# A change to a kernel

A Trainium2 kernel in raw Bass. Each change is traced through the code before it is run; then its result is given, and at the end why.

## The inputs

From the reference program:

~~~python
D_MODEL = 1024
BATCH = 1
SEQ = 1024
DEPTH = 1
HEAD_DIM = 64
ATTN_WIDTH = D_MODEL // 2
CONV_WIDTH = D_MODEL - ATTN_WIDTH
N_Q_HEADS = ATTN_WIDTH // HEAD_DIM
N_KV_HEADS = 2
GQA_GROUP = N_Q_HEADS // N_KV_HEADS
KV_WIDTH = N_KV_HEADS * HEAD_DIM
WINDOW = 128
BLOCK = 128
ROT_DIM = HEAD_DIM // 4
ROPE_THETA = 500000.0
CONV_W = 3
D_FF = 2816
N_MOD = 9
LN_EPS = 1e-5
DN_ALPHA = (2.0 * DEPTH) ** 0.25
DN_BETA = (8.0 * DEPTH) ** -0.25
IN_WIDTH = ATTN_WIDTH + 2 * KV_WIDTH + 3 * CONV_WIDTH
kernel_name = "hybrid_swa_sink_shortconv_macaron_deepnorm_adaln"
_drawn_inputs = setup_inputs
def setup_inputs(seed: int = 0) -> dict:
    key = jax.random.key(seed)
    ks = jax.random.split(key, 20)
    nrm = lambda k, shape, s: jax.random.normal(k, shape, jnp.float32) * s
    L, D = DEPTH, D_MODEL
    x = jax.random.normal(ks[0], (BATCH, SEQ, D), jnp.float32)
    c = jax.random.normal(ks[1], (BATCH, D), jnp.float32)
    offsets = jax.random.randint(ks[2], (BATCH, 1), 0, 1024, dtype=jnp.int32)
    positions = offsets + jnp.arange(SEQ, dtype=jnp.int32)[None, :]
    return {
        "x": x,
        "c": c,
        "positions": positions,
        "w_ada": nrm(ks[3], (L, D, N_MOD * D), 0.1 * D ** -0.5),
        "b_ada": nrm(ks[4], (L, N_MOD * D), 0.01),
        "ffn1_w_gate_up": nrm(ks[5], (L, D, 2 * D_FF), D ** -0.5),
        "ffn1_w_down": nrm(ks[6], (L, D_FF, D), DN_BETA * D_FF ** -0.5),
        "ln1_g": 1.0 + nrm(ks[7], (L, D), 0.02),
        "ln1_b": nrm(ks[8], (L, D), 0.02),
        "w_in": nrm(ks[9], (L, D, IN_WIDTH), D ** -0.5),
        "conv_w": nrm(ks[10], (L, CONV_W, CONV_WIDTH), CONV_W ** -0.5),
        "attn_sinks": nrm(ks[11], (L, N_Q_HEADS), 1.0),
        "w_out": nrm(ks[12], (L, D, D), DN_BETA * D ** -0.5),
        "ln2_g": 1.0 + nrm(ks[13], (L, D), 0.02),
        "ln2_b": nrm(ks[14], (L, D), 0.02),
        "ffn2_w_gate_up": nrm(ks[15], (L, D, 2 * D_FF), D ** -0.5),
        "ffn2_w_down": nrm(ks[16], (L, D_FF, D), DN_BETA * D_FF ** -0.5),
        "ln3_g": 1.0 + nrm(ks[17], (L, D), 0.02),
        "ln3_b": nrm(ks[18], (L, D), 0.02),
    }
def setup_inputs(seed=0):
    import zlib
    import numpy as np
    out = dict(_drawn_inputs(seed))
    spreads = {}
    factors = {'b_ada': 5.093,
     'attn_sinks': 8.0,
     'ln2_g': 2.714,
     'ln2_b': 2.839,
     'ln3_g': 2.878,
     'ln3_b': 2.903}
    for name, (base, spread) in spreads.items():
        noise = np.random.default_rng([zlib.crc32(name.encode()), seed]).standard_normal(out[name].shape)
        drawn = base * np.exp(spread * noise) if base else spread * noise
        out[name] = __import__('jax').numpy.asarray(drawn.astype(out[name].dtype))
    for name, factor in factors.items():
        out[name] = (out[name] * factor).astype(out[name].dtype)
    return out
~~~

## The kernel

This version passes the check below. Parts that the changes do not touch are left out, as marked.

~~~python
from contextlib import ExitStack
import numpy as np
import concourse.bass as bass
import concourse.mybir as mybir
from concourse.alu_op_type import AluOpType as ALU
F32 = mybir.dt.float32
F32R = mybir.dt.float32r
I32 = mybir.dt.int32
ACT = mybir.ActivationFunctionType
AXX = mybir.AxisListType.X
P = 128
D = 1024
SEQ = 1024
KT = D // P
TT = SEQ // P
HALF = 512
D_FF = 2816
FC = D_FF // (2 * P)
HEAD_DIM = 64
N_HEADS = 8
PAIRS = N_HEADS // 2
# ... lines 22 to 35 left out
STRIPS_BEFORE = STRIPS - FC
PI = float(np.pi)
UNITS_FFN = 4 * FC
MIX0 = UNITS_FFN
FFN2_0 = MIX0 + 2 + 4 * PAIRS
CHUNK_MIX = FC
CHUNK_FFN2 = FC + PAIRS
PROD_MIX = 2 * FC
# ... lines 44 to 58 left out
def unit(base, c, k):
    return base + 4 * c + k, base // 2 + 2 * c + k // 2, k % 2
# ... lines 61 to 63 left out
def build(nc, t, out):
    with ExitStack() as ctx:
        def sb(name, shape, dt=F32):
            return ctx.enter_context(nc.sbuf_tensor(name, shape, dt))
        def sem(name):
            return ctx.enter_context(nc.semaphore(name))
# ... lines 70 to 108 left out
        ps_unit = [ctx.enter_context(nc.psum_tensor(f"ps_unit{i}", [P, 2, HALF], F32)) for i in range(2)]
        ps_down = [ctx.enter_context(nc.psum_tensor(f"ps_down{i}", [P, 2, HALF], F32)) for i in range(2)]
        ps_mod = ps_down[1][:, 0, 0:4]
        ps_score = ps_down[0]
        ps_probsT = ps_down[1][:, 0, :].rearrange("p (k h q) -> p k h q", k=2, h=2)
        ps_attn = ps_down[1][:, 1, :]
# ... lines 115 to 127 left out
        s_mod = sem("mod_ready")
# ... lines 129 to 135 left out
        s_unit = sem("unit_done")
        s_uhalf = sem("last_units_first_half_done")
        s_silu = sem("silu_first_half_ready")
        s_pfree = [sem(f"unit_psum_read{i}") for i in range(2)]
# ... lines 140 to 147 left out
        s_y = sem("y_added")
# ... lines 149 to 154 left out
        s_ev = sem("h_affine_done")
# ... lines 156 to 177 left out
        s_rs = sem("rope_steps")
        s_rope = sem("rope_done")
        s_vT = sem("v_transposed")
        s_v = sem("v_ready")
        s_conv = sem("conv_steps")
        s_sc = sem("scores_ready")
        s_sm = sem("softmax_steps")
        s_msk = sem("scores_masked")
        s_max = sem("maximum_ready")
        s_exp = sem("exponentials_ready")
        s_p = sem("probs_ready")
        s_pT = sem("probs_transposed")
        s_pTc = sem("probsT_copied")
        s_pv = sem("values_summed")
        s_ahi = sem("attention_hi")
        s_ow = sem("out_affine_loaded")
        s_og = sem("out_gained")
        s_ogp = sem("out_gained_gpsimd")
        s_oa = sem("out_rows_ready_gpsimd")
        s_on = sem("out_rows_ready_vector")
        s_out = sem("out_stored")
        const_loads = ((const_rows[COL_C:COL_LN, :], t["c"].rearrange("a (r n) -> (a r) n", n=P)),
                       (ident[:], t["ident"][:, :]),
                       (const_rows[8:16, :], t["ln1_g"].rearrange("(r n) -> r n", n=P)),
                       (const_rows[16:24, :], t["ln1_b"].rearrange("(r n) -> r n", n=P)),
                       (const_rows[24:32, :], t["ln2_g"].rearrange("(r n) -> r n", n=P)),
                       (const_rows[32:40, :], t["ln2_b"].rearrange("(r n) -> r n", n=P)),
                       (const_rows[COL_BADA:COL_CONV, :], t["b_ada"].rearrange("(r n) -> r n", n=P)),
                       (const_rows[COL_CONV:N_COLS, :], t["conv_w"].rearrange("a (r n) -> (a r) n", n=P)))
        w_gu = [t["ffn1_w_gate_up"], t["ffn2_w_gate_up"]]
        w_dn = [t["ffn1_w_down"], t["ffn2_w_down"]]
# ... lines 209 to 215 stand in the diff
                eng.wait_ge(s_hp, on_gpsimd)
            else:
                eng.wait_ge(s_h, n + 1 - on_gpsimd)
        def await_stage_h(eng, stage):
            eng.wait_ge(s_hp, POOL_TILES * (stage + 1))
            eng.wait_ge(s_h, (2 * KT - POOL_TILES) * (stage + 1))
        def strip_part(n, i):
            if isinstance(n, int) and n in early_strips:
                return early_strips[n][i].rearrange("p a (b n) -> p (a b) n", n=HALF)
            return strip[:, 4 * i:4 * i + 4, :]
        def acc_of(n):
            return strip_acc[n % 2 if isinstance(n, int) and n < STRIPS_BEFORE else 1]
        @block.sync
        def _(sp):
            def wait_place(sem_, value):
                if not isinstance(value, int):
                    value = sp.to_reg(value)
                    sp.wait_ge(s_sink, 16)
                sp.wait_ge(sem_, value)
            def load_strip(n):
                for i in range(2):
                    if isinstance(n, int) and n <= 3:
                        free = None if n < 3 else 4 + 4 * i
                    else:
                        free = sp.snap(8 * n - 4 + 4 * i)
                    src = t["w_ada"][HALF * i:HALF * (i + 1), bass.ds(HALF * n, HALF)]
                    if free is not None:
                        wait_place(s_acc, free)
                    loaded = s_strip_early[n] if isinstance(n, int) and n in early_strips else s_strip
                    sp.dma_start(strip_part(n, i), src.rearrange("(k p) n -> p k n", p=P)
                                 ).then_inc(loaded[i], 16)
            def unit_columns(n, c, k):
                if isinstance(n, int) and MIX0 <= n < FFN2_0:
# ... lines 249 to 251 left out
                    elif n == MIX0 + 2:
                        col = ATTN_W + KV_W
                    elif n == MIX0 + 1 or kind == 3:
# ... lines 255 to 269 left out
            def load_unit(n, c, k):
                pieces = list(unit_columns(n, c, k))
                if not (isinstance(n, int) and n < 2):
# ... lines 273 to 275 left out
            def load_down(q, i, src0, src1):
                free = None if isinstance(q, int) and q == 0 else sp.snap(2 * q + i - 1)
                srcs = [w[bass.ds(r, 64), :] for w, r in (src0, src1)]
                if free is not None:
                    wait_place(s_dlo, free)
                for m, src in enumerate(srcs):
                    sp.dma_start(raw_down[64 * m:64 * m + 64, i, :], src).then_inc(s_rawd[i], 16)
            def load_down_ffn(f, c):
                q = (0, CHUNK_FFN2)[f] + c
# ... lines 285 to 290 left out
            def ffn_body(f, c, strip_n=None):
                base = (0, FFN2_0)[f]
# ... lines 293 to 299 left out
            def load_x(half):
                for n in range(4 * half, 4 * half + 4):
                    sp.dma_start(y[:, n, :], t["x"][P * n:P * n + P, :]).then_inc(s_x[half], 16)
# ... lines 303 to 327 left out
            with sp.Fori(1, FC - 1) as c:
# ... lines 329 to 360 left out
            load_unit(FFN2_0, (1, 0), 0)
            load_unit(FFN2_0 + 1, (1, 0), 1)
# ... lines 363 to 368 left out
            load_unit(FFN2_0 + 2, (1, 0), 2)
            load_unit(FFN2_0 + 3, (1, 0), 3)
            ffn_body(1, 0)
            with sp.Fori(1, FC - 1) as c:
# ... lines 373 to 381 left out
        def _(pe):
            def three(ps, st_hi, st_lo, mv_hi, mv_lo, first, last):
                n = len(ps)
                for i in range(n):
                    pe.matmul(ps[i], st_hi, mv_hi[i], start=first, stop=False)
                for i in range(n):
                    pe.matmul(ps[i], st_hi, mv_lo[i], start=False, stop=False)
                for i in range(n):
                    mm = pe.matmul(ps[i], st_lo, mv_hi[i], start=False, stop=last)
                return mm
            def halves(x):
                return [x[:, HALF * i:HALF * (i + 1)] for i in range(2)]
            def unit_kstep(par, k, parts=(0, 1)):
                w = slice(P * k, P * k + P)
                ps = [ps_unit[par][:, i, :] for i in parts]
                hi = [halves(h_hi[:, k, :])[i] for i in parts]
                lo = [halves(h_lo[:, k, :])[i] for i in parts]
                return three(ps, wu_hi[:, par, w], wu_lo[:, par, w], hi, lo, k == 0, k == KT - 1)
            def begin_unit(u):
                n, before, par = u
                pe.wait_ge(s_wlo, n + 1)
                if not (isinstance(before, int) and before == 0):
                    pe.wait_ge(s_pfree[par], before)
            def run_unit(u, beside=()):
                begin_unit(u)
                for k in range(KT):
                    mm = unit_kstep(u[2], k)
                    if k == KT - 1:
                        mm.then_inc(s_unit, 1)
                    if k < len(beside) and beside[k]:
                        beside[k]()
            def down_part(q, n, i, mods=None):
                if n == 0:
                    pe.wait_ge(s_dlo, 2 * q + i + 1)
                if n % 4 == 0:
                    pe.wait_ge(s_act[i], 2 * q + n // 4 + 1)
                if i == 0 and n == 1 and isinstance(q, int) and CHUNK_MIX <= q < CHUNK_FFN2:
                    pe.wait_ge(s_act[0], 2 * q + 2)
                if i == 0 and not (isinstance(q, int) and q == 0 and n < 2):
                    pe.wait_ge(s_y, 8 * q + n - 1)
                if i == 0 and n == 1 and mods is not None:
                    pe.wait_ge(s_mod, mods)
                ps = [ps_down[n % 2][:, m, :] for m in range(2)]
                tok = slice(P * n, P * n + P)
                return three(ps, act_hi[:, i, tok], act_lo[:, i, tok], halves(wd_hi[:, i, :]),
                             halves(wd_lo[:, i, :]), i == 0, i == 1)
            def down_all(q, tiles=range(TT), mods=None, late=False):
                tiles = list(tiles)
                if late:
                    for n in tiles[:2]:
                        down_part(q, n, 0, mods)
                    for n in tiles[:2]:
                        down_part(q, n, 1).then_inc(s_down, 1)
                    tiles = tiles[2:]
                for n in tiles:
                    down_part(q, n, 0, mods)
                    down_part(q, n, 1).then_inc(s_down, 1)
            def transpose_rows(stage, half, d):
                if stage == 0:
                    pe.wait_ge(s_x[half], 64)
# ... lines 442 to 483 stand in the diff
                transpose_rows(stage, 0, 1)
                down_all(q, (TT - 1,))
            def sum_strip(n, q=0):
                pe.wait_ge(s_acc, 8 * n + 8)
                if not isinstance(n, int) or n > 0:
                    pe.wait_ge(s_mod, n)
                if not isinstance(q, int) or q > 0:
                    pe.wait_ge(s_y, 8 * q)
                for i in range(4):
                    mm = pe.matmul(ps_mod[:, i:i + 1], acc_of(n)[:, P * i:P * i + P], ones[:, 0:1],
                                   start=True, stop=True)
                mm.then_inc(s_modmm, 1)
            def spread_gate(stage, q):
                pe.wait_ge(s_diag, stage + 1)
                if q > 0:
                    pe.wait_ge(s_y, 8 * q)
                for d in range(KT):
                    mm = pe.matmul(ps_down[0][:, d // 4, P * (d % 4):P * (d % 4) + P], ones[:],
                                   diag[:, P * d:P * d + P], start=True, stop=True)
# ... lines 503 to 509 stand in the diff
                if late_sum:
                    down_all(q0 + c, mods=strip_n)
                    sum_strip(strip_n, q0 + c + 1)
                    return
                if strip_n is not None:
                    sum_strip(strip_n, q0 + c)
                down_all(q0 + c, mods=None if strip_n is None else strip_n + 1)
            def last_chunk(f):
                base, q = ((0, FC - 1), (FFN2_0, CHUNK_FFN2 + FC - 1))[f]
                run_unit(unit(base, FC - 1, 1))
                for g in range(2):
                    for kind in (2, 3):
                        u = unit(base, FC - 1, kind)
                        if g == 0:
                            begin_unit(u)
                        for k in range(KT):
                            mm = unit_kstep(u[2], k, (g,))
                            if k == KT - 1:
                                mm.then_inc((s_uhalf, s_unit)[g], 1)
                            if f == 0 and kind == 2 and g == 0 and k == KT - 2:
                                sum_strip(STRIPS - 1, q)
                            if f == 0 and kind == 3 and g == 1 and k >= KT - 3:
                                transpose_rows(1, 0, k - (KT - 3))
                    if g == 0 or f == 1:
                        down_all(q, range(4 * g, 4 * g + 4), STRIPS if f == 0 else None, late=True)
                    else:
                        turns = iter(range(3, KT))
                        for i in range(2):
                            for n in (4, 5):
                                mm = down_part(q, n, i)
                                if i == 1:
                                    mm.then_inc(s_down, 1)
                                transpose_rows(1, 0, next(turns))
                        down_all(q, (6,))
                        transpose_rows(1, 0, next(turns))
                        down_all(q, (7,))
            pe.wait_ge(s_const, 16 * len(const_loads))
            pe.transpose(ps_unit[0][:, 0, 0:N_COLS], const_rows, ident[0:N_COLS, 0:N_COLS]
                         ).then_inc(s_colsT, 1)
            pe.wait_ge(s_ones, 16 * 3)
            for n in range(4):
                sum_strip(n)
# ... lines 552 to 566 stand in the diff
            pe.wait_ge(s_gate, 2)
            for b in range(TT):
                mm = pe.transpose(ps_down[0][:, b // 4, P * (b % 4):P * (b % 4) + P],
                                  sg[:, P * b:P * b + P], ident[:])
            mm.then_inc(s_vT, 1)
            def score(j, b):
                n = TT * j + b
                if b == 0:
                    pe.wait_ge(s_rope, 2 + j)
                    pe.wait_ge(s_v, 1)
                    pe.wait_ge(s_y, 8 * (CHUNK_MIX + j))
                if n >= 1:
                    pe.wait_ge(s_msk, n)
                k0 = P * (b - 1) if b else 0
                for h in range(2):
                    r = slice(64 * h, 64 * h + 64)
                    o0 = 256 * (b % 2)
                    mm = pe.matmul(ps_score[:, h, o0 + (0 if b else P):o0 + 256], q_t[r, P * b:P * b + P],
                                   k_t[r, k0:P * b + P], start=True, stop=True)
                mm.then_inc(s_sc, 1)
            def turn_probs(j, b):
                n = TT * j + b
                pe.wait_ge(s_p, n + 1)
                if n >= 1:
                    pe.wait_ge(s_pTc, n)
                for k in range(0 if b else 1, 2):
                    for h in range(2):
                        mm = pe.transpose(ps_probsT[:, k, h, :], scores[:, b % 2, h, P * k:P * k + P],
                                          ident[:])
                mm.then_inc(s_pT, 1)
            def values(j, b):
                n = TT * j + b
                pe.wait_ge(s_pTc, n + 1)
                if b % 4 == 0 and n >= 4:
                    pe.wait_ge(s_act[0], 2 * CHUNK_MIX + n // 4)
                for h in range(2):
                    for k in range(0 if b else 1, 2):
                        mm = pe.matmul(ps_attn[64 * h:64 * h + 64, P * (b % 4):P * (b % 4) + P],
                                       v_blk[:, b - 1 + k, 64 * h:64 * h + 64], probsT[:, b % 2, k, h, :],
                                       start=k == (0 if b else 1), stop=k == 1)
                mm.then_inc(s_pv, 1)
            for j in range(PAIRS):
                steps = [None] * 32
                for b in range(TT):
                    steps[3 * b] = lambda b=b: score(j, b)
                    steps[3 * b + 4] = lambda b=b: turn_probs(j, b)
                    steps[3 * b + 5] = lambda b=b: values(j, b)
                run_unit(unit(MIX0, j, 3), steps[0:8])
                run_unit(unit(MIX0, j, 4), steps[8:16])
                run_unit(unit(MIX0, j, 5), steps[16:24])
                if j + 1 < PAIRS:
                    run_unit(unit(MIX0, j, 6), steps[24:32])
                    down_all(CHUNK_MIX + j)
                else:
                    for s in steps[24:32]:
# ... lines 622 to 628 stand in the diff
            last_chunk(1)
        @block.scalar
        def _(act):
            def split_unit(u):
                n, before, par = u
                act.wait_ge(s_rawu[par], 32 * before + 32)
                if not (isinstance(n, int) and n < 2):
                    act.wait_ge(s_unit, n - 1)
                act.activation(wu_hi[:, par, :], raw_unit[:, par, :], ACT.Copy).then_inc(s_whi, 1)
            def split_down(q):
                for i in range(2):
                    act.wait_ge(s_dgate, 2 * q + i + 1)
                    if not (isinstance(q, int) and q == 0):
                        act.wait_ge(s_down, 8 * q)
                    act.activation(wd_hi[:, i, :], raw_down[:, i, :], ACT.Copy).then_inc(s_dhi, 1)
            def silu_gate(u):
                n, before, par = u
                act.wait_ge(s_unit, n + 1)
                if not (isinstance(before, int) and before == 0):
                    act.wait_ge(s_pfree[1], before)
                act.activation(sg, flat(ps_unit[par]), ACT.Silu).then_inc(s_pfree[par], 1)
            def h_taken(stage):
                await_stage_h(act, stage)
            def product_hi(m, i, q, u, halves=(0, 1)):
                for g in halves:
                    if g == 0:
                        act.wait_ge(s_prod, m + 1)
                        if not (isinstance(q, int) and q == 0):
                            act.wait_ge(s_down, 8 * q)
                    else:
                        act.wait_ge(s_pfree[1], u[1] + 1)
                    at = slice(HALF * g, HALF * g + HALF)
                    act.activation(act_hi[:, i, at], prod[:, at], ACT.Copy).then_inc(s_phi, 1)
            def h_out(stage, half, d):
                n = 16 * stage + 8 * half + d
                act.wait_ge(s_tr, n + 1)
                act.wait_ge(s_aff, stage + 1)
                if n >= 4:
                    await_h(act, n - 4)
                act.activation(h_tmp[n % 4], rows_psum(n), ACT.Identity,
                               bias=affine[:, stage, 1, d:d + 1], scale=affine[:, stage, 0, d:d + 1]
                               ).then_inc(s_ev, 1)
# ... lines 671 to 681 left out
            def last_silu(f, g):
                n, before, par = unit((0, FFN2_0)[f], FC - 1, 2)
                if g == 0:
                    act.wait_ge(s_uhalf, 2 * f + 1)
                    act.wait_ge(s_pfree[1], before)
                else:
                    act.wait_ge(s_unit, n + 1)
                at = slice(HALF * g, HALF * g + HALF)
                act.activation(sg[:, at], ps_unit[par][:, g, :], ACT.Silu).then_inc((s_silu, s_pfree[par])[g], 1)
# ... lines 691 to 699 left out
            def last_chunk(f):
                base, q, m = ((0, FC - 1, PROD_MIX - 1), (FFN2_0, CHUNK_FFN2 + FC - 1, PROD_FFN2 + 2 * FC - 1))[f]
                ln = 2 * f
                rows = OUT_POOL if f else None
                split_unit(unit(base, FC - 1, 2))
                split_unit(unit(base, FC - 1, 3))
                product_hi(m - 1, 0, q, unit(base, FC - 1, 1))
                split_down(q)
                last_silu(f, 0)
                if f == 0:
                    rope_sines()
                product_hi(m, 1, q, unit(base, FC - 1, 3), (0,))
                deviation(ln, 0)
                for n in range(4):
                    if n < 3:
                        deviation(ln, n + 1)
                    else:
                        last_silu(f, 1)
                    if rows is None or n in rows:
                        normalise(ln, n)
                if f == 0:
                    split_unit(unit(base, FC, 0))
                    act.wait_ge(s_rdram, 48)
                    for d in range(3):
                        h_out(1, 0, d)
                product_hi(m, 1, q, unit(base, FC - 1, 3), (1,))
                if f:
                    normalise_tiles(ln, range(4, TT), rows)
                    return
                h_out(1, 0, 3)
                h_out(1, 0, 4)
                h_out(1, 0, 5)
                deviation(ln, 4)
                h_out(1, 0, 6)
                for n in range(4, TT):
                    if n == 5:
# ... lines 736 to 742 stand in the diff
                    h_out(1, 1, d)
            def ffn_body(f, c, gate=None):
                base, q0, m0 = ((0, 0, 0), (FFN2_0, CHUNK_FFN2, PROD_FFN2))[f]
                split_unit(unit(base, c, 2))
                split_unit(unit(base, c, 3))
                product_hi(m0 + 2 * c, 0, q0 + c, unit(base, c, 1))
                silu_gate(unit(base, c, 2))
                split_unit(unit(base, c, 4))
                if gate == 0:
                    product_hi(m0 + 2 * c + 1, 1, q0 + c, unit(base, c, 3))
                    gate_out(gate)
                    split_unit(unit(base, c, 5))
                    split_down(q0 + c)
                else:
                    if gate is not None:
                        gate_out(gate)
                    split_down(q0 + c)
                    split_unit(unit(base, c, 5))
                    product_hi(m0 + 2 * c + 1, 1, q0 + c, unit(base, c, 3))
                silu_gate(unit(base, c, 4))
            def gate_out(stage):
                act.wait_ge(s_gatemm, stage + 1)
                q = (0, CHUNK_MIX, CHUNK_FFN2)[stage]
                if q:
                    act.wait_ge(s_dgate, 2 * q)
                act.activation(gate_row, flat(ps_down[0]), ACT.Copy).then_inc(s_gate, 1)
            def rope_sines():
                act.wait_ge(s_rt, ROPE_STEPS)
                act.activation(rope_w[:, 2, :], rope_w[:, 2, :], ACT.Sin).then_inc(s_sin, 1)
                act.activation(rope_w[:, 3, :], rope_w[:, 3, :], ACT.Sin).then_inc(s_sin, 1)
            for dst, src in const_loads[1::2]:
                act.dma_start(dst, src).then_inc(s_const, 16)
# ... lines 775 to 779 left out
            split_unit(unit(0, 0, 0))
            for d in range(KT):
                h_out(0, 0, d)
            split_unit(unit(0, 0, 1))
# ... lines 784 to 788 left out
            with act.Fori(1, FC - 1) as c:
                ffn_body(0, c)
            last_chunk(0)
            def copy_out(dst, u):
                n, before, par = u
                act.wait_ge(s_unit, n + 1)
                act.activation(dst, flat(ps_unit[par]), ACT.Copy).then_inc(s_pfree[par], 1)
# ... lines 796 to 802 left out
            split_unit(unit(MIX0, 0, 2))
            h_taken(1)
            copy_out(k_t, unit(MIX0, 0, 0))
            act.wait_ge(s_pfree[0], MIX0 // 2 + 1)
            swap_rotary(k_t, 0)
            split_unit(unit(MIX0, 0, 3))
            copy_out(q_t, unit(MIX0, 0, 1))
            act.wait_ge(s_pfree[1], MIX0 // 2 + 1)
# ... lines 811 to 814 left out
            act.activation(v_tok, flat(ps_down[0]), ACT.Copy).then_inc(s_v, 1)
# ... lines 816 to 836 left out
            split_unit(unit(MIX0, 0, 4))
            for j in range(PAIRS):
# ... lines 839 to 849 left out
                split_unit(unit(MIX0, j, 5))
# ... lines 851 to 854 left out
                split_unit(unit(MIX0, j, 6) if not last else unit(FFN2_0, 0, 0))
# ... lines 856 to 860 left out
                split_unit(unit(MIX0, j, 7) if not last else unit(FFN2_0, 0, 1))
                if not last:
                    copy_out(q_t, unit(MIX0, j, 6))
                    act.wait_ge(s_pfree[0], MIX0 // 2 + 4 + 2 * j)
                    swap_rotary(q_t, 2 + j)
                    split_unit(unit(MIX0, j + 1, 4))
# ... lines 867 to 873 left out
            silu_gate(unit(FFN2_0, 0, 0))
            ffn_body(1, 0, gate=2)
            with act.Fori(1, FC - 1) as c:
# ... lines 877 to 879 left out
        def _(dve):
            def split_unit(u):
                n, before, par = u
                dve.wait_ge(s_whi, n + 1)
                dve.tensor_tensor(wu_lo[:, par, :], raw_unit[:, par, :], wu_hi[:, par, :].bitcast(F32),
                                  ALU.subtract).then_inc(s_wlo, 1)
# ... lines 886 to 890 left out
            def glu(u, m, i, q):
                n, before, par = u
                dve.wait_ge(s_unit, n + 1)
                dve.wait_ge(s_pfree[0], before + 1)
                if not (isinstance(q, int) and q == 0 and i == 0):
                    dve.wait_ge(s_act[1 - i], 2 * q + 2 * i)
                product_halves(sg, par)
            def product_halves(x, par):
                for g, signal in enumerate((s_prod, s_pfree[par])):
                    at = slice(HALF * g, HALF * g + HALF)
                    dve.tensor_tensor(prod[:, at], x[:, at], ps_unit[par][:, g, :], ALU.mult
                                      ).then_inc(signal, 1)
            def last_glu(f, g):
                base, q = ((0, FC - 1), (FFN2_0, CHUNK_FFN2 + FC - 1))[f]
                n, before, par = unit(base, FC - 1, 3)
# ... lines 906 to 909 left out
                else:
                    dve.wait_ge(s_unit, n + 1)
                    dve.wait_ge(s_pfree[0], before + 1)
                at = slice(HALF * g, HALF * g + HALF)
                dve.tensor_tensor(prod[:, at], sg[:, at], ps_unit[par][:, g, :], ALU.mult
                                  ).then_inc((s_prod, s_pfree[par])[g], 1)
# ... lines 916 to 921 left out
            def strip_products(n):
                for k in range(KT):
                    part = strip_part(n, k // 4)[:, k % 4, :]
                    if k % 4 == 0:
                        if isinstance(n, int) and n in early_strips:
                            dve.wait_ge(s_strip_early[n][k // 4], 16)
                        else:
                            dve.wait_ge(s_strip[k // 4], 16 if isinstance(n, int) and n == 0 else 16 * (n - 1))
                    acc = acc_of(n)
                    if k == 0:
                        early = isinstance(n, int) and n <= STRIPS_BEFORE
# ... lines 933 to 940 left out
            def mod_out(n):
                dve.wait_ge(s_modmm, n + 1)
                dve.tensor_tensor(mod[:, bass.ds(4 * n, 4)], ps_mod, cols[:, bass.ds(COL_BADA + 4 * n, 4)],
                                  ALU.add).then_inc(s_mod, 1)
            def affine_cols(stage):
                sh, sc = mod[:, 24 * stage:24 * stage + 8], mod[:, 24 * stage + 8:24 * stage + 16]
                a, b = affine[:, stage, 0, :], affine[:, stage, 1, :]
                if stage == 0:
                    dve.tensor_scalar(a, sc, 1.0, None, ALU.add).then_inc(s_ln, 1)
                    dve.tensor_scalar(b, sh, 0.0, None, ALU.add).then_inc(s_ln, 1)
                    dve.wait_ge(s_ln, steps(2))
# ... lines 952 to 957 left out
                dve.wait_ge(s_ln, steps(2))
                dve.tensor_tensor(b, b, sh, ALU.add).then_inc(s_aff, 1)
            ln_count = [0]
            def steps(n):
                ln_count[0] += n
                return ln_count[0]
            def gate_diagonal(stage):
# ... lines 965 to 967 left out
                dve.wait_ge(s_ln, steps(1))
# ... lines 969 to 973 left out
            def h_split(n):
                d, at = n % KT, slice(HALF * (n // KT % 2), HALF * (n // KT % 2) + HALF)
                dve.wait_ge(s_ev, n + 1)
                dve.tensor_copy(h_hi[:, d, at], h_tmp[n % 4]).then_inc(s_hhi, 1)
                if not pool_splits(n):
                    dve.wait_ge(s_hhi, n + 1)
                    dve.tensor_tensor(h_lo[:, d, at], h_tmp[n % 4], h_hi[:, d, at].bitcast(F32),
                                      ALU.subtract).then_inc(s_h, 1)
            def add_y(q, n, stage=None):
# ... lines 983 to 985 left out
                elif not (isinstance(q, int) and q == 0):
                    dve.wait_ge(s_y, 8 * q + n - 7)
                dve.tensor_tensor(y[:, n, :], y[:, n, :], flat(ps_down[n % 2]), ALU.add).then_inc(s_y, 1)
# ... lines 989 to 996 left out
            def await_residual(stage, n):
                if stage == 0:
                    dve.wait_ge(s_resd, n + 1)
                elif n % 2:
# ... lines 1001 to 1011 left out
            def statistics(ln, q, n):
# ... lines 1013 to 1022 left out
                elif m >= 4:
                    dve.wait_ge(s_norm, m - 3)
                dve.wait_ge(s_y, 8 * q + n + 1)
                for i in range(2):
                    dve.bn_stats(s[:, 6 * i:6 * i + 6], y[:, n, HALF * i:HALF * i + HALF]).then_inc(s_ln, 1)
                dve.wait_ge(s_ln, steps(2))
                dve.bn_aggr(s[:, 12:14], s[:, 0:12]).then_inc(s_var, 1)
            def ln_turn(stage, q):
# ... lines 1031 to 1033 left out
                for i in range(3):
                    h_split(16 * stage + i)
                statistics(ln, q, TT - 1)
                h_split(16 * stage + 3)
                invert(ln, TT - 1)
                for i in range(4, 2 * KT):
                    h_split(16 * stage + i)
            def last_chunk(f):
                base, q, m = ((0, FC - 1, PROD_MIX - 1), (FFN2_0, CHUNK_FFN2 + FC - 1, PROD_FFN2 + 2 * FC - 1))[f]
                ln = 2 * f
                split_unit(unit(base, FC - 1, 2))
# ... lines 1045 to 1047 left out
                glu(unit(base, FC - 1, 1), m - 1, 0, q)
                split_unit(unit(base, FC - 1, 3))
                product_lo(m - 1, 0)
                split_down(q)
                if f == 0:
                    mod_out(STRIPS - 1)
                    dve.wait_ge(s_mod, STRIPS)
# ... lines 1055 to 1059 left out
                product_lo(m, 1, (0,))
                for n in range(4):
                    statistics(ln, q, n)
                if f:
                    dve.wait_ge(s_ow, 64)
                    gained(0)
                    invert(ln, 3)
                    gained(1)
                    out_affine(0)
                    out_affine(1)
                    last_glu(f, 1)
                    product_lo(m, 1, (1,))
                    for n in range(4, TT):
                        statistics(ln, q, n)
                    gained(5)
                    invert(ln, TT - 1)
                    out_affine(5)
                    for n in (6, 7):
                        gained(n)
                        out_affine(n)
                    return
                invert(ln, 3)
                split_unit(unit(base, FC, 0))
                h_split(16)
                h_split(17)
                last_glu(f, 1)
                h_split(18)
                product_lo(m, 1, (1,))
                h_split(19)
                h_split(20)
                statistics(ln, q, 4)
                h_split(21)
# ... lines 1092 to 1101 stand in the diff
                dve.wait_ge(s_var, 2 * TT + n + 1)
                dve.scalar_tensor_tensor(y[:, n, :], y[:, n, :], ln_s[:, n % 4, 12:13], out_g_row,
                                         ALU.subtract, ALU.mult).then_inc(s_og, 1)
            def out_affine(n):
                dve.wait_ge(s_stat, 2 * TT + n + 1)
                dve.wait_ge(s_og, OUT_VECTOR.index(n) + 1)
                dve.scalar_tensor_tensor(y[:, n, :], y[:, n, :], ln_s[:, n % 4, 20:21], out_b_row,
                                         ALU.mult, ALU.add).then_inc(s_on, 1)
            def ffn_body(f, c, strip_n=None, first=False):
                base, q0, m0 = ((0, 0, 0), (FFN2_0, CHUNK_FFN2, PROD_FFN2))[f]
                split_unit(unit(base, c, 2))
                glu(unit(base, c, 1), m0 + 2 * c, 0, q0 + c)
                product_lo(m0 + 2 * c, 0)
                split_unit(unit(base, c, 3))
                if first and f:
                    for n in range(1, TT, 2):
                        residual(2, n)
                if first and not f:
                    gate_of_ffn1()
                    glu(unit(base, c, 3), m0 + 2 * c + 1, 1, q0 + c)
                    product_lo(m0 + 2 * c + 1, 1)
                    strip_products(6)
                    split_unit(unit(base, c, 5))
                    split_down(q0 + c)
                    mod_out(6)
                    strip_products(strip_n)
                else:
                    if strip_n is not None:
                        strip_products(strip_n)
                    split_unit(unit(base, c, 4))
                    split_down(q0 + c)
                    glu(unit(base, c, 3), m0 + 2 * c + 1, 1, q0 + c)
                    product_lo(m0 + 2 * c + 1, 1)
                    split_unit(unit(base, c, 5))
                    if strip_n is not None:
                        mod_out(strip_n)
                for n in range(TT):
                    add_y(q0 + c, n, 2 * f if first else None)
                if strip_n is not None and first:
                    mod_out(strip_n)
            def gate_of_ffn1():
                strip_products(4)
                split_unit(unit(0, 0, 4))
                mod_out(4)
                strip_products(5)
                mod_out(5)
                dve.wait_ge(s_mod, 6)
                gate_diagonal(0)
            dve.memset(eps[:], LN_EPS).then_inc(s_eps, 1)
            dve.wait_ge(s_colsT, 1)
            dve.tensor_copy(cols[:], ps_unit[0][:, 0, 0:N_COLS]).then_inc(s_cols, 1)
            dve.wait_ge(s_cond, 1)
            strip_products(0)
            strip_products(1)
            for n in range(2, 4):
                mod_out(n - 2)
                strip_products(n)
            mod_out(2)
            split_unit(unit(0, 0, 0))
            mod_out(3)
# ... lines 1162 to 1170 stand in the diff
                done = [0]
                pos, tmp, ang, turns = (rope_w[:, i, :] for i in (0, 1, 3, 2))
                def step(ins):
                    ins.then_inc(s_rt, 1)
                    done[0] += 1
                    dve.wait_ge(s_rt, done[0])
                dve.wait_ge(s_pos, 16 * (ROT // 2))
                step(dve.tensor_copy(tmp, pos.bitcast(I32)))
                step(dve.tensor_scalar(ang, tmp, rope_c[:, 0:1], None, ALU.mult))
                step(dve.tensor_scalar(turns, ang, 1.0 / (2 * PI), None, ALU.mult))
                step(dve.tensor_scalar(turns, turns, ROUND_1, None, ALU.add))
                step(dve.tensor_scalar(turns, turns, -ROUND_1, None, ALU.add))
                step(dve.tensor_scalar(tmp, turns, ROUND_2K, None, ALU.add))
                step(dve.tensor_scalar(tmp, tmp, -ROUND_2K, None, ALU.add))
                step(dve.tensor_tensor(turns, turns, tmp, ALU.subtract))
                for part in (TWO_PI_1, TWO_PI_2, TWO_PI_3):
                    for n in (tmp, turns):
                        step(dve.scalar_tensor_tensor(ang, n, -part, ang, ALU.mult, ALU.add))
                step(dve.tensor_scalar(turns, ang, PI, -PI, ALU.min, ALU.max))
                step(dve.tensor_scalar(ang, ang, PI / 2, None, ALU.add))
                step(dve.tensor_scalar(tmp, ang, PI, -2 * PI, ALU.is_gt, ALU.mult))
                step(dve.tensor_tensor(ang, ang, tmp, ALU.add))
                step(dve.tensor_scalar(ang, ang, PI, -PI, ALU.min, ALU.max))
                assert done[0] == ROPE_STEPS
            ffn_body(0, 0, 7, first=True)
            with dve.Fori(1, FC - 1) as c:
                ffn_body(0, c, STRIPS_BEFORE + c)
            last_chunk(0)
            gate_diagonal(1)
            split_unit(unit(MIX0, 0, 2))
            scale_rows(1)
# ... lines 1202 to 1215 left out
            split_unit(unit(MIX0, 0, 3))
# ... lines 1217 to 1220 left out
            split_unit(unit(MIX0, 0, 4))
# ... lines 1222 to 1263 left out
            def conv(j):
                w = [cols[:, COL_CONV + 4 * tap + j:COL_CONV + 4 * tap + j + 1] for tap in range(3)]
                dve.wait_ge(s_unit, MIX0 + 4 * j + 5)
                dve.wait_ge(s_pfree[1], MIX0 // 2 + 2 * j + 2)
                dve.tensor_tensor(sg, sg, flat(ps_unit[0]), ALU.mult).then_inc(s_pfree[0], 1)
                yield
                dve.wait_ge(s_pfree[0], MIX0 // 2 + 2 * j + 3)
# ... lines 1271 to 1279 left out
            def conv_gate(j):
                dve.wait_ge(s_unit, MIX0 + 4 * j + 6)
                dve.wait_ge(s_conv, 3 * j + 3)
                product_halves(prod, 1)
            for j in range(PAIRS):
# ... lines 1285 to 1289 left out
                split_unit(unit(MIX0, j, 5))
# ... lines 1291 to 1294 left out
                split_unit(unit(MIX0, j, 6) if not last else unit(FFN2_0, 0, 0))
# ... lines 1296 to 1307 left out
                split_unit(unit(MIX0, j, 7) if not last else unit(FFN2_0, 0, 1))
                if not last:
# ... lines 1310 to 1314 left out
                    split_unit(unit(MIX0, j + 1, 4))
# ... lines 1316 to 1321 left out
            ffn_body(1, 0, first=True)
            with dve.Fori(1, FC - 1) as c:
# ... lines 1324 to 1326 left out
        def _(pool):
# ... lines 1328 to 1366 left out
            with pool.Fori(1, FC) as c:
                gate_down(c)
            for stage, q in ((1, CHUNK_MIX), (2, CHUNK_FFN2)):
# ... lines 1370 to 1385 left out
            with pool.Fori(1, FC) as c:
                gate_down(CHUNK_FFN2 + c)
# ... lines 1388 to 1420 left out
~~~

## The check

Each version is built for the chip and then run in the instruction-level simulator with its race detector on. The run must end, and the outputs must be finite and agree with the reference within bounds. A version can fail by a data race, a semaphore race, a deadlock, NaN or inf, wrong values, a read of memory that it has not written, or a refusal by the build. The simulator fills memory that was never written with NaN and refuses most reads of bytes that still belong to an earlier tile.

## Change 1, to the kernel above

~~~diff
--- before.py
+++ after.py
@@ -209,7 +209,9 @@
         rope_dram = nc.dram_tensor("rope_values", (3, P, SEQ // 16), F32, kind="Internal").ap()
         block = ctx.enter_context(nc.Block())
         def rows_psum(n):
-            return ps_unit[n % 2][:, 0, :] if n // KT == 2 else ps_unit[1][:, n % 2, :]
+            if n // KT % 2:
+                return ps_down[1][:, n % 2, :]
+            return ps_unit[n % 2][:, 0 if n // KT == 2 else 1, :]
         def await_h(eng, n):
             on_gpsimd = sum(pool_splits(m) for m in range(n + 1))
             if pool_splits(n):
@@ -442,42 +444,53 @@
                 else:
                     pe.wait_ge(s_norm, 8 * (stage - 1) + 4 * half + 4)
                 n = 16 * stage + 8 * half + d
-                if stage == 1 and n % KT == 0:
-                    if half == 0:
+                if d == 0:
+                    if half:
+                        if stage:
+                            pe.wait_ge(s_y, 8 * (0, FC, CHUNK_FFN2)[stage])
+                        else:
+                            pe.wait_ge(s_mod, 4)
+                    elif stage == 1:
                         pe.wait_ge(s_silu, 1)
                         pe.wait_ge(s_prod, PROD_MIX)
-                    else:
-                        pe.wait_ge(s_pfree[1], MIX0 // 2)
-                if stage == 2 and half == 0 and d == 0:
-                    pe.wait_ge(s_pfree[1], FFN2_0 // 2)
+                    elif stage == 2:
+                        for free in s_pfree:
+                            pe.wait_ge(free, FFN2_0 // 2)
                 if n >= 2:
                     pe.wait_ge(s_ev, n - 1)
                 for i in range(4):
                     mm = pe.transpose(rows_psum(n)[:, P * i:P * i + P],
                                       y[:, 4 * half + i, P * d:P * d + P], ident[:])
                 mm.then_inc(s_tr, 1)
-            def first_unit(stage, base):
-                begin_unit(unit(base, 0, 0))
+            def first_units(stage, base):
+                u = [unit(base, 0, k) for k in range(2)]
                 steps = [(half, d) for half in range(2) for d in range(KT)]
+                def turn_and_step(turns, i):
+                    if i < turns:
+                        transpose_rows(stage, *steps[i])
+                    half, d = steps[i - 3]
+                    await_h(pe, 2 * KT * stage + i - 3)
+                    return unit_kstep(0, d, (half,))
+                begin_unit(u[0])
                 if stage == 1:
-                    pe.wait_ge(s_ev, 16 + KT)
-                    for d in range(KT):
-                        await_h(pe, 16 + d)
-                        unit_kstep(0, d, (0,))
-                        if d >= KT - 2:
-                            transpose_rows(1, 1, d - (KT - 2))
-                    first = KT + 2
+                    pe.wait_ge(s_ev, 2 * KT + KT)
                 else:
-                    first = 2
-                for i in range(first, len(steps) + 3):
-                    if i < len(steps):
-                        transpose_rows(stage, *steps[i])
-                    if i >= first + 1:
-                        half, d = steps[i - 3]
-                        await_h(pe, 16 * stage + i - 3)
-                        mm = unit_kstep(0, d, (half,))
+                    transpose_rows(stage, *steps[2])
+                for i in range(3, KT + 3):
+                    turn_and_step(0 if stage == 1 else KT, i)
+                begin_unit(u[1])
+                pe.wait_ge(s_ev, 2 * KT * stage + KT)
+                for k in range(KT):
+                    unit_kstep(1, k, (0,))
+                for i in range(KT, KT + 3):
+                    transpose_rows(stage, *steps[i])
+                for i in range(KT + 3, len(steps) + 3):
+                    mm = turn_and_step(len(steps), i)
                 mm.then_inc(s_unit, 1)
-                pe.wait_ge(s_ev, 16 * (stage + 1))
+                for k in range(KT):
+                    mm = unit_kstep(1, k, (1,))
+                mm.then_inc(s_unit, 1)
+                pe.wait_ge(s_ev, 2 * KT * (stage + 1))
             def down_and_turn(q, stage):
                 down_all(q, range(TT - 1), late=True)
                 transpose_rows(stage, 0, 0)
@@ -503,7 +516,8 @@
                 mm.then_inc(s_gatemm, 1)
             def ffn_body(f, c, strip_n=None, beside=((), (), ()), late_sum=False):
                 base, q0 = ((0, 0), (FFN2_0, CHUNK_FFN2))[f]
-                run_unit(unit(base, c, 1))
+                if not (isinstance(c, int) and c == 0):
+                    run_unit(unit(base, c, 1))
                 run_unit(unit(base, c, 2), beside[0])
                 run_unit(unit(base, c, 3), beside[1])
                 run_unit(unit(base, c, 4), beside[2])
@@ -552,15 +566,14 @@
             transpose_rows(0, 0, 0)
             transpose_rows(0, 0, 1)
             pe.wait_ge(s_cols, 1)
-            first_unit(0, 0)
+            first_units(0, 0)
             ffn_body(0, 0, 7, ((None,) * 7 + (lambda: sum_strip(4),), (None,) * 5 + (lambda: sum_strip(5),),
                                (lambda: spread_gate(0, 0), *(None,) * 6, lambda: sum_strip(6))),
                      late_sum=True)
             with pe.Fori(1, FC - 1) as c:
                 ffn_body(0, c, STRIPS_BEFORE + c)
             last_chunk(0)
-            first_unit(1, MIX0)
-            run_unit(unit(MIX0, 0, 1))
+            first_units(1, MIX0)
             spread_gate(1, FC)
             run_unit(unit(MIX0, 0, 2))
             pe.wait_ge(s_pfree[0], MIX0 // 2 + 2)
@@ -622,7 +635,7 @@
                         if s:
                             s()
             down_and_turn(CHUNK_MIX + PAIRS - 1, 2)
-            first_unit(2, FFN2_0)
+            first_units(2, FFN2_0)
             ffn_body(1, 0, beside=((), (lambda: spread_gate(2, CHUNK_FFN2),), ()))
             with pe.Fori(1, FC - 1) as c:
                 ffn_body(1, c)
@@ -736,7 +749,7 @@
                         h_out(1, 0, 7)
                     if n + 1 < TT:
                         deviation(ln, n + 1)
-                    else:
+                    if n == 5:
                         split_unit(unit(base, FC, 1))
                     normalise(ln, n)
                 for d in range(KT):
@@ -1092,10 +1105,10 @@
                 statistics(ln, q, 5)
                 h_split(22)
                 h_split(23)
+                split_unit(unit(base, FC, 1))
                 statistics(ln, q, 6)
                 statistics(ln, q, 7)
                 invert(ln, 7)
-                split_unit(unit(base, FC, 1))
                 for d in range(KT):
                     h_split(16 + KT + d)
             def gained(n):
@@ -1162,9 +1175,9 @@
             dve.wait_ge(s_mod, 4)
             affine_cols(0)
             for n in range(2 * KT):
-                h_split(n)
                 if n == KT:
                     split_unit(unit(0, 0, 1))
+                h_split(n)
             for n in range(TT):
                 residual(0, n)
             def rope_angles():
~~~

### Trace

1. Hunks in order.
   - `rows_psum`: odd halves go to `ps_down[1][:, n % 2, :]`; even halves go to `ps_unit[n % 2]`, bank 0 in stage 1 and bank 1 in stages 0 and 2.
   - `transpose_rows`: the first transpose of each half gets new waits on `s_y`, `s_mod`, `s_silu`, `s_prod`, or both `s_pfree`.
   - `first_unit` becomes `first_units`: units k=0 and k=1 together. It touches `ps_unit[0]`, `ps_unit[1]`, `s_wlo`, `s_ev`, `s_unit`.
   - PE `ffn_body` skips `run_unit(unit(base, c, 1))` for integer c == 0.
   - Call sites: stages 0, 1 and 2 call `first_units`; `run_unit(unit(MIX0, 0, 1))` goes.
   - ACT `last_chunk(0)`: `split_unit(unit(base, FC, 1))` moves from n == 7 to n == 5, still after `deviation(ln, n + 1)`.
   - DVE `last_chunk(0)`: the matching split moves from after `invert(ln, 7)` to before `statistics(ln, q, 6)`.
   - DVE start: `split_unit(unit(0, 0, 1))` now precedes `h_split(8)`.

2. Stage 0 banks. Transposes n=0..7 land in `ps_unit[n % 2][:, 1, :]`. Unit 0's first half accumulates in `ps_unit[0][:, 0, :]`, another 2 KiB bank. The constants sit in `ps_unit[0][:, 0, 0:N_COLS]`, and `pe.wait_ge(s_cols, 1)` precedes `first_units`. The Trainium skill states that a `first_mm` matmul clears bits over its own bank only, so neighbouring banks do not disturb each other. Does unit 1 overwrite rows that ACT still reads? `pe.wait_ge(s_ev, 2 * KT * stage + KT)` asks for 8 before any write of `ps_unit[1]`, which closes it.

3. Stage 0, half 1 goes to `ps_down[1]`, bank 0 of which holds `ps_mod`. The wait `s_mod >= 4` follows the reads of strips 0 to 3, and `sum_strip(4)` is issued only after `s_ev >= 16`. Those accesses are ordered.

4. Stage 0 progress. Transposes 0 and 1 come from the caller and 2 from `steps[2]`; the loop i=3..10 issues 3..7 and runs ksteps 0..7. Then PE waits for `s_wlo >= 2`. ACT performs split(1) after `h_out(0, 0, 7)`, which of the transposes needs none after 7; DVE performs split(1) after `h_split(7)`. Neither needs half 1. After that come transposes 8, 9, 10, then i=11..18 with ksteps 8..15 and transposes 11..15. Every transpose appears once, and the chain advances.

5. Unit counts. Unit 0 increments `s_unit` at its last second-half kstep, and unit 1 increments next. The body then starts with unit 2, so n + 1 remains the value each consumer expects. Under `Fori`, c is not an integer, so unit k=1 still runs. No unit is lost or doubled.

6. Stage 1 on PE. Half 0 rows keep `ps_unit[n % 2][:, 0, :]`, guarded as before by `s_silu` and `s_prod`. `first_units(1, MIX0)` begins unit 44, waits `s_ev >= 24`, and runs eight ksteps. `begin_unit(u[1])` then wants `s_wlo >= 46` for n=45. Only after that are half 1 transposes issued. Their guard `s_y >= 88` covers eleven chunks of eight adds, hence all reads of `ps_down[1]`. The dependence on an early split of unit 45 explains the two moved lines; both orders need tracing.

7. ACT order in `last_chunk(0)`, from the printed lines: `h_out(1, 0, 5)`, `deviation(ln, 4)`, `h_out(1, 0, 6)`, then the loop.
   - n=4: `deviation(5)`, `normalise(4)`.
   - n=5: `h_out(1, 0, 7)`, `deviation(6)`, `split_unit(45)`, `normalise(5)`.
   - n=6: `deviation(7)`, `normalise(6)`. n=7: `normalise(7)`.

   The increment that takes `s_whi` to 46 therefore lies behind `deviation(6)`.

8. DVE order: `statistics(4)`, `h_split(21)`, `statistics(5)`, `h_split(22)`, `h_split(23)`, `split_unit(45)`, `statistics(6)`, `statistics(7)`, `invert(7)`. The split begins with `dve.wait_ge(s_whi, n + 1)`, which is 46. Can another split supply that value? `s_whi` rises once per ACT unit split; units 0..44 give 45, and unit 45 itself gives the 46th. Nothing else printed increments it.

9. Does `deviation(6)` need `statistics(6)`? Its body is left out. The printed producers are `dve.bn_stats(...)` and `dve.bn_aggr(s[:, 12:14], ...).then_inc(s_var, 1)`, the second run once per tile. The printed consumer `gained(n)` waits `s_var` at `2 * TT + n + 1`, so the count names the tile. A deviation of tile 6 has to come from that tile's variance, which only `statistics(ln, q, 6)` writes. In the old order the DVE ran `statistics(6)` directly after `h_split(23)`, and both splits came after every tile's statistics, so the question did not arise.

10. The cycle: ACT at n=5 waits in `deviation(6)` for tile 6's variance. DVE waits in `split_unit(45)` for `s_whi >= 46` before it reaches `statistics(6)`. ACT reaches the split only after `deviation(6)`. PE waits on `s_wlo >= 46` as well. The Trainium skill describes ACT and DVE queues as strict FIFO, so neither engine can pass its blocked instruction. Every schedule meets this.

11. Could the cycle break at an earlier position? `h_split(23)` needs `h_out(1, 0, 7)`, which ACT issues before `deviation(6)`, so DVE does reach the split. `normalise(4)` depends on tile 4 only, and `statistics(5)` is already past. Both engines arrive at the two blocked waits.

12. Stage 2, briefly. Unit 63 is split inside the mixing loop on both engines, ahead of `ln_turn`. Half 0 rows wait for both `s_pfree` at 31, and half 1 waits for `s_y >= 120`. No further fault shows there.

13. Weighing: the PSUM relocation and counts hold. The circular wait between ACT's `deviation(6)` and DVE's `split_unit(45)` is certain if the unseen `deviation` waits for the variance it consumes, and without that wait the read would itself be unordered. The forecast is a deadlock near the end of the first FFN's last chunk.

Verdict before the run: it deadlocks (chance of passing: 5 in 100).

### Result

The version deadlocked.

~~~text
DeadlockException: Deadlock detected!
simulate(): machine quiescent with 12 timeline(s) still parked — deadlock:
  Core 0: DVE waits for ACT, ACT waits for DVE.
  The program has branches, so an instruction said to be still to come may never run.
  Core 0: DVE is stuck at I-6406 (TensorTensor, kernel.py:897): unit_weights_hi (Sem123) is 45 and must be >= 46. ACT I-4993 (Activation, kernel.py:650) would add 1, but comes 2 instructions after I-4990, where ACT is stuck; 28 more instructions would add to it.
  Core 0: ACT is stuck at I-4990 (Activation, kernel.py:688): variance_ready (Sem142) is 6 and must be >= 7. DVE I-6417 (BNStatsAggregate, kernel.py:1042) would add 1, but comes 7 instructions after I-6406, where DVE is stuck; 17 more instructions would add to it.
  Core 0: PE is stuck at I-1764 (EventSemaphore, just before kernel
~~~

## Trying a fix

Step 10 found this cycle. DVE's TensorTensor is `split_unit` for unit 45, with `unit_weights_hi` 45 of 46; ACT's line 688 is `deviation(6)`, with `variance_ready` 6 of 7. The PE line is cut. Running `statistics(6)` first supplies the seventh variance and keeps the split early.

~~~diff
--- before.py
+++ after.py
@@ -1106,6 +1106,6 @@
                 h_split(22)
                 h_split(23)
+                statistics(ln, q, 6)
                 split_unit(unit(base, FC, 1))
-                statistics(ln, q, 6)
                 statistics(ln, q, 7)
                 invert(ln, 7)
~~~

`statistics(6)` raises the variance count to 7, ACT leaves `deviation(6)` and splits unit 45, and DVE then follows before `statistics(7)`. The down products and half 0 transposes precede unit 45 on PE, and no count changes. The left-out lines of `statistics`, the load order on the sync engine, or a PSUM fault that the deadlock hid remain risks. They look small beside the closed cycle. Chance of passing: 83 in 100.

The patched version passed the check.

The run confirms that the deadlock is gone; no chip ran the patched version. The patch cures the fault and adds no wait. DVE's split now stands behind `statistics(ln, q, 6)`, so it gives up one statistics step of the early split, while staying ahead of `statistics(ln, q, 7)`. ACT's order around the same split is another place to mend. The forecast's left-out lines of `statistics` caused no failure.

## Why change 1 failed

The rule is that a cross-engine wait must not sit ahead of what the other engine needs in order to reach its increment. It follows from the code and from the Trainium skill's strict FIFO queues for ACT and DVE, so a chip would hang too (not run).

Before the change both splits stood behind all the statistics: ACT's in the last turn of its loop, DVE's after `invert(ln, 7)`.

The trace in hindsight. The forecast was right, and by the right cause. Steps 7 to 10 decided it.

Step 1 is false in "The first transpose of each half gets new waits on `s_y`, `s_mod`, `s_silu`, `s_prod`": the `s_silu` and `s_prod` waits already stood there for stage 1, the `s_pfree[1]` wait already stood there for stage 2, and stage 0's first half gets none. Step 2's "before any write of `ps_unit[1]`" holds for unit 1's writes alone: the transposes of odd n in half 0 write `ps_unit[1]` before that wait.

Step 9 inferred the wait in `deviation` from left-out lines; the message settles it. Steps 2 to 6 and 12 found no fault in the bank move and the counts, and the patched version, which keeps both, passed.

To carry over. When a paired step is moved earlier on two in-order engines, write both queues side by side from that point. Check that the producer's increment needs nothing that the consumer issues only after its wait.
